# A change to a kernel

A Trainium2 kernel in raw Bass. Each change is traced through the code before it is run; then its result is given, and at the end why.

## The inputs

From the reference program:

~~~python
D_MODEL = 1024
BATCH = 1
SEQ = 256
DEPTH = 1
ATT_HEADS = 8
ATT_KV_HEADS = 2
ATT_HEAD_DIM = 64
ATT_GROUP = ATT_HEADS // ATT_KV_HEADS
WINDOW = 128
BLOCK = 128
ML_HEADS = 4
ML_HEAD_DIM = 128
ML_CHUNK = 64
CONV_WIDTH = 4
MEM_LEN = 256
X_HEADS = 4
X_HEAD_DIM = 128
N_GROUPS = 4
EXPERTS_PER_GROUP = 8
N_EXPERTS = N_GROUPS * EXPERTS_PER_GROUP
TOP_K = 2
D_EXPERT = 512
MOE_BLOCK = 128
EPS = 1e-6
ATT_Q = ATT_HEADS * ATT_HEAD_DIM
ATT_KV = ATT_KV_HEADS * ATT_HEAD_DIM
ML_W = ML_HEADS * ML_HEAD_DIM
MIX_WIDTH = ATT_Q + ML_W
IN_SPLITS = [ATT_Q, ATT_KV, ATT_KV, 2 * ML_W, ML_W, ML_W, 2 * ML_HEADS]
IN_COLS = sum(IN_SPLITS)
IN_OFFSETS = [int(v) for v in np.cumsum(IN_SPLITS)[:-1]]
DEPTH_2 = 2
N_MIXERS = 4
D_FF = 2816
REL_BUCKETS = 32
REL_MAX_DIST = 2048
REL_HEADS = 8
A_HEADS = 8
A_HEAD_DIM = D_MODEL // A_HEADS
IDX_HEADS = 8
IDX_DIM = 64
TOPK_MAX = 256
Q_BLOCK = 128
A_IN = 3 * D_MODEL + IDX_HEADS * IDX_DIM + IDX_DIM + IDX_HEADS
B_CHUNK = 128
B_GROUPS = 8
def setup_inputs(seed=0):
    out = dict(first_inputs(seed))
    for name, value in second_inputs(seed + 1).items():
        if name != "x":
            out[name + "_2"] = value
    return out
def setup_inputs(seed=0):
    import zlib
    import numpy as np
    out = dict(_drawn_inputs(seed))
    spreads = {}
    factors = {'norm_cross': 8.0,
     'norm_mem': 4.162,
     'b_router_group': 16.131,
     'b_router_expert': 4.452,
     'b_b_in_2': 4.06,
     'b_ln_g_2': 3.416,
     'b_ln_b_2': 8.0,
     'norm_ffn': 3.106,
     'b_b_sp_2': 3.334}
    for name, (base, spread) in spreads.items():
        noise = np.random.default_rng([zlib.crc32(name.encode()), seed]).standard_normal(out[name].shape)
        drawn = base * np.exp(spread * noise) if base else spread * noise
        out[name] = __import__('jax').numpy.asarray(drawn.astype(out[name].dtype))
    for name, factor in factors.items():
        out[name] = (out[name] * factor).astype(out[name].dtype)
    return out
~~~

## The kernel

This version passes the check below. Parts that the changes do not touch are left out, as marked.

~~~python
import itertools
import numpy as np
import concourse.bass as bass
from concourse import mybir
from contextlib import ExitStack
F32 = mybir.dt.float32
F32R = mybir.dt.float32r
I32 = mybir.dt.int32
ALU = mybir.AluOpType
ACT = mybir.ActivationFunctionType
AX = mybir.AxisListType
NEG = -1.0e30
# ... lines 13 to 15 left out
SPLIT = 3
PART = 2048
# ... lines 18 to 25 left out
GAIN = {"convb": 0, "convw": 8, "ffn": 40}
T = range(2)
# ... lines 28 to 60 left out
    def up(self, name):
        assert name not in self.now, name
        self.n += self.step
        self.now[name] = self.n
        return self.sem, self.step
    def at(self, name):
        assert not self.known or name in self.known, name
        return self.sem, self.known.get(name, self.step)
# ... lines 69 to 72 left out
def weight_parts():
    parts, stage = [], {}
    def cols(name, at, c0, c1):
        for k in (0, 4):
            parts.append((4, c1 - c0, [(name, at, 128 * k, c0, c1)]))
# ... lines 78 to 83 left out
    def ffn(name, i, j):
# ... lines 85 to 89 left out
    def joined(name, at, spans):
        for k in (0, 4):
            parts.append((4, sum(c1 - c0 for c0, c1 in spans), [(name, at, 128 * k, c0, c1) for c0, c1 in spans]))
# ... lines 93 to 109 left out
    stage["moe"] = len(parts)
    def both(kind, j, blocks):
        stage[kind, j] = (len(parts), len(parts) + 1)
        for r, c in blocks:
            parts.append((4, 1024, [("w_e_" + kind, (0, 2 * j + x), r, c, c + 512) for x in T]))
    rows, columns = ((0, 0), (512, 0)), ((0, 0), (0, 512))
    for j in PAIRS:
        both("gate", j, rows)
        if j:
            both("down", j - 1, columns)
        both("up", j, rows)
    both("down", 15, columns)
    ffn("f0", 0, 0)
# ... lines 123 to 131 left out
    ffn("f1", 0, 1)
    ffn("f2", 1, 0)
# ... lines 134 to 141 left out
    ffn("f3", 1, 1)
    stage["end"] = len(parts)
    return parts, stage
def packed_weights(inputs):
    out = []
    for nk, w, blocks in weight_parts()[0]:
        x = np.concatenate([inputs[name][at][r0:r0 + 128 * nk, c0:c1] for name, at, r0, c0, c1 in blocks], 1)
# ... lines 149 to 151 left out
    buffer, left, after, extra = {}, {}, {}, {}
# ... lines 153 to 159 left out
        after[j] = None
# ... lines 161 to 164 left out
PLACES = {"ua": ((5672, 4096),), "ub": ((38472, 4096),), "uc": ((42568, 4096),), "ud": ((46664, 4096),),
          "ue": ((9768, 4096),), "uf": ((13864, 2048), (50760, 2048)), "ug": ((20008, 4096),), "uh": ((24104, 4096),),
          "ui": ((28200, 4096),), "uj": ((15912, 4096),)}
OPEN = tuple(PLACES)
FILL = (("uf", 0), ("uc", 1), ("ua", 0), ("ua", 1), ("ub", 1), ("ub", 0), ("ue", 0), ("ug", 0), ("uh", 1), ("uc", 0),
        ("ud", 0), ("ud", 1), ("ue", 1), ("uf", 1), ("ug", 1), ("ui", 0), ("uh", 0), ("ui", 1), ("uj", 0), ("uj", 1))
SPLITS, LAST = ("ug", "uh", "ui"), ("ub", "ud", "uj")
STEADY = tuple(n for n in OPEN if n not in SPLITS)
RINGS = {"w0": "ua", "w1": "ua", "w2": "ue", "w3": "ue", "w4": "uf"}
def expert_places(first, n):
    at, oldest = {}, list(OPEN)
    for x in range(n):
        some = OPEN if x < n - 20 else STEADY if x < n - len(LAST) else LAST
        at[first + x] = next(p for p in oldest if p in some)
        oldest.remove(at[first + x])
        oldest.append(at[first + x])
    return at, sorted(RINGS, key=lambda p: (oldest.index(RINGS[p]), p))
# ... lines 182 to 188 stand in the diff
        self.nc, self.a, self.out = nc, a, out
        self.base = -(-nc.sbuf_base // 32) * 32
        self.signals, self.counts = {}, counts
# ... lines 192 to 194 left out
        self.first, self.memory, self.cross, self.moe, self.f0, self.A, self.f1, self.f2, self.B, self.f3, self.end = [
            Stage(make, n) for n in STAGES]
        self.rest = Stage(make, "rest")
        self.w_hi, self.w_lo, self.w_used = make("w_hi"), make("w_lo"), make("w_used")
        self.d = {n: make("d_" + n, 16) for n in LANDINGS}
        self.parts, self.at = weight_parts()
        first, f0 = self.at["moe"], self.at["f0"]
# ... lines 202 to 212 left out
        self.halved = [self.at["up", 15][1], *self.at["down", 15]]
        self.part_at = [0] + list(itertools.accumulate(128 * nk * w for nk, w, _ in self.parts))
        split = [i for i in range(len(self.parts)) if i not in self.expert]
        self.buffer, self.left, self.after, self.extra = split_plan(split, self.at["a_out"])
        for x in range(SPLIT):
            self.left[f0 + x] = max(i for i in self.expert if place[i] in SPLITS)
        at = self.place
# ... lines 220 to 225 left out
        self.ring = at("ring", 5672, RING, PART)
        self.XT = (at("XTh", 15912, 8, 256, dtype=F32R), at("XTl", 17960, 8, 256, dtype=F32R))
        self.wh = at("wh", 20008, SPLIT, PART, dtype=F32R)
        self.wl = at("wl", 26152, SPLIT, PART, dtype=F32R)
        self.PS = ctx.enter_context(nc.psum_tensor("PS", [128, 4096], F32))
        self.xn_d = nc.dram_tensor("xn_d", (256, 1024), F32, kind="Internal").ap()
        self.y_d = nc.dram_tensor("y_d", (512, 1024), F32, kind="Internal").ap()
        self.toep = nc.dram_tensor("toep", (8, 128, 512), F32, kind="Internal").ap()
        self.ident, self.iota, self.ones = [self.const(n) for n in ("ident", "iota", "ones")]
        late = self.cst[:, CONST_AT["eye"][0]:CONST_AT["eye"][0] + LATE_W]
        self.late, self.places, self.before, self.slot = late, late[:, 0:256], late[:, 256:288], late[:, 288:296]
# ... lines 237 to 253 left out
        here = self.here
        self.MT = (here("MTh", 0, 8, 256, dtype=F32R), here("MTl", 2048, 8, 256, dtype=F32R))
# ... lines 256 to 280 left out
        self.W0 = here("W0", 0, PART)
        self.xsm = here("xsm", 0, 2, 1024)
        self.PT = [here(f"PT{x}", 256 * x, 256, dtype=F32R) for x in T]
        self.sg, self.hr_ = here("sg", 512, 512), here("hrows", 1024, 512)
# ... lines 285 to 302 stand in the diff
        self.gseat = here("gseat", 20864, 32)
        self.rseat, self.most = self.gseat[:, 16:32], self.ints[:, 64:65]
        self.upper_r = at("upper_r", 4136, 2, 256, dtype=F32R)
# ... lines 306 to 308 left out
        self.od = at("od", 19496, 2, 4, 32, dtype=F32R)
# ... lines 310 to 313 left out
        self.hT = (here("hTh", 2048, 22, 256, dtype=F32R), here("hTl", 7680, 22, 256, dtype=F32R))
# ... lines 315 to 325 left out
        self.ident_r = here("ident_r", 14976, 128, dtype=F32R)
        self.mk = (here("mk0", 15104, 128, dtype=F32R), here("mk1", 15232, 256, dtype=F32R))
        self.more_a = (here("more_ah", 6144, PART, dtype=F32R), here("more_al", 8192, PART, dtype=F32R))
        self.uT, self.vv = here("uT", 0, 24, 256), here("vv", 6144, 6, 2, 512)
        self.yT = (here("yTh", 6144, 24, 256, dtype=F32R), here("yTl", 0, 24, 256, dtype=F32R))
# ... lines 331 to 336 left out
    def place(self, name, o, *dims, dtype=F32):
        n = int(np.prod(dims))
        assert self.base + 4 * (o + n) <= self.nc.sbuf_usable_end, name
        return self.nc.alloc_sbuf_tensor_at(name, [128, *dims], dtype, offset=self.base + 4 * o).ap()
    def here(self, name, o, *dims, dtype=F32):
        return self.place(name, A0 + o, *dims, dtype=dtype)
# ... lines 343 to 349 left out
    def bank(self, b, n=512, o=0):
        return self.PS[:, b * 512 + o:b * 512 + o + n]
    def gate_bank(self, m, h, c, t):
        return 4 + 2 * t + c % 2 if m is self.f0 else 4 - h + 2 * (c % 2) + t
    def col(self, name, k=0, n=1):
        o = GAIN[name] + k
        return self.gcol[:, o:o + n]
    def raw(self, i):
        n, p = self.parts[i][0] * self.parts[i][1], self.lands[i]
        return self.ring[:, int(p[1]), 0:n]
    def unit_half(self, i, h):
        own = self.units[self.lands[i]]
# ... lines 362 to 367 stand in the diff
    def part_in(self, i):
        return self.a["wt"][self.part_at[i]:self.part_at[i + 1]].rearrange("(p n) -> p n", p=128)
    def pieces(self, i):
        n, b = self.parts[i][0] * self.parts[i][1], self.buffer[i]
        both = (self.wh[:, b, :], self.wl[:, b, :]) if b < SPLIT else self.more_a
        return [x[:, 0:n] for x in both]
# ... lines 374 to 377 left out
def opened(k, place, h):
    m, c, co = k.first, k.cross, k.at["co"]
    return {"ua": ((k.w_lo.at(co - 2),), (k.w_lo.at(co - 1),)), "ub": ((m.s.at("hq1"),), (c.pe.at("xt1.1"), c.s.at("sq1"))),
            "uc": ((c.pe.at("qt1"),), (m.pe.at("ht1"), m.v.at("kc3"))), "ud": ((c.pe.at("sc1.1"),), (c.pe.at("pt1"),)),
            "ue": ((k.w_lo.at(co),), (k.w_lo.at(co + 1),)), "uf": ((k.w_lo.at(co - 3),), (c.pe.at("o1"),)),
            "ug": ((k.w_used.at(co - 1),), (k.w_used.at(co),)), "uh": ((k.w_used.at(co + 1),), (k.w_used.at(co - 1),)),
            "ui": ((k.w_used.at(co),), (k.w_used.at(co + 1),)),
# ... lines 385 to 390 stand in the diff
        for ready in opened(k, place, h):
            sp.wait_ge(*ready)
        load_half(sp, k, i, h, k.landing(i).up((i, int((place, 1 - h) in FILL[0:FILL.index((place, h))]))))
def load_part(sp, k, i):
    if i >= len(k.parts):
        return
# ... lines 397 to 403 stand in the diff
            for h in T:
                load_half(sp, k, i, h, k.landing(i).up((i, h)))
        else:
            sp.dma_start(k.units[k.lands[i]][0], k.part_in(i)).then_inc(*k.landing(i).up((i, 1)))
# ... lines 408 to 410 left out
    if i == k.at["f0"]:
        for x in T:
            sp.dma_start(k.raw(i)[:, HALVES[x]], k.part_in(i)[:, HALVES[x]]).then_inc(
                *(k.landing(i).up(i) if x else k.d["halff"].up(i)))
        return
    sp.dma_start(k.raw(i), k.part_in(i)).then_inc(*k.landing(i).up(i))
def split_hi(s, k, i):
# ... lines 418 to 421 left out
    s.wait_ge(*k.landing(i).at(i))
    s.activation(k.pieces(i)[0], k.raw(i), ACT.Copy).then_inc(*k.w_hi.up(i))
# ... lines 424 to 429 left out
HALVES = (slice(0, 1024), slice(1024, 2048))
def split_half_hi(s, k, i, x):
    s.wait_ge(*(k.landing(i).at(i) if x else k.d[f"half{i}"].at(i)))
    s.activation(k.pieces(i)[0][:, HALVES[x]], k.raw(i)[:, HALVES[x]], ACT.Copy).then_inc(
# ... lines 434 to 443 left out
def rows_of(pe, o, xt, kx, t, w, kw, c0, c1, first, final):
    return three(pe, o, [x[:, kx, 128 * t:128 * t + 128] for x in xt], [x[:, kw, c0:c1] for x in w], first, final)
# ... lines 446 to 448 left out
def add_rows(v, k, m, name, t, nn, b, scale=None):
    xv = k.X[:, t, 512 * nn:512 * nn + 512]
    if scale is None:
        v.tensor_tensor(xv, k.bank(b), xv, ALU.add).then_inc(*m.v.up(name))
    else:
        v.scalar_tensor_tensor(xv, k.bank(b), scale, xv, ALU.mult, ALU.add).then_inc(*m.v.up(name))
def entry_bank(h, t, nn):
    return h + 2 * t + nn if isinstance(h, int) else h[2 * t + nn]
def enter_half(pe, k, m, t, nn, h, xg=None):
# ... lines 458 to 461 left out
        mm = pe.transpose(k.bank(entry_bank(h, t, nn), 128, 128 * j), src[:, t, o:o + 128], k.ident)
    mm.then_inc(*m.pe.up(f"xt{t}.{nn}"))
def enter_tensor(pe, k, m, t, h, xg=None):
    for nn in T:
        enter_half(pe, k, m, t, nn, h, xg)
def enter_gain(v, k, m, t, nn, ready, landed=None, gain=None, xg=None, x=None):
# ... lines 468 to 473 left out
def enter_high(s, k, m, t, h, xt=None, halves=T):
    for nn in halves:
        s.wait_ge(*m.pe.at(f"xt{t}.{nn}"))
        s.activation((k.XT if xt is None else xt)[0][:, 4 * nn:4 * nn + 4, 128 * t:128 * t + 128],
                     k.bank(entry_bank(h, t, nn)).rearrange("p (k i) -> p k i", k=4), ACT.Copy).then_inc(
# ... lines 479 to 482 left out
def plain_half(pe, k, t, nn):
    pe.wait_ge(*k.cross.v.at(f"xx{t}.{nn}"))
    for j in range(4):
        o = 512 * nn + 128 * j
        mm = pe.transpose(k.bank(2 * t + nn, 128, 128 * j), k.X[:, t, o:o + 128], k.ident)
    mm.then_inc(*k.moe.pe.up(f"xt{t}.{nn}"))
def plain_copy(s, k, t, nn):
    s.wait_ge(*k.moe.pe.at(f"xt{t}.{nn}"))
    s.activation(k.xcol[:, 4 * nn:4 * nn + 4, 128 * t:128 * t + 128],
                 k.bank(2 * t + nn).rearrange("p (k i) -> p k i", k=4), ACT.Copy).then_inc(*k.moe.s.up(f"xc{t}.{nn}"))
def moe_squares(s, k, t):
    s.wait_ge(*k.cross.v.at(f"xx{t}.1"))
    s.activation(k.sqm, k.X[:, t, :], ACT.Square, accum_out=k.ss[:, t:t + 1]).then_inc(*k.moe.s.up(f"sq{t}"))
# ... lines 496 to 500 left out
    for nn in halves:
# ... lines 502 to 557 left out
def tail_vector(v, k, m, i, h, nxt, scale=None):
    for t in T:
        for nn in T:
            v.wait_ge(*(k.w_used.at(i) if (t, nn) == (1, 1) else m.pe.at(f"d{t}.{nn}")))
            add_rows(v, k, m, f"x{t}.{nn}", t, nn, h + 2 * t + nn, scale)
# ... lines 563 to 578 left out
def end_rows(v, k, t, c0, c1, name):
    v.wait_ge(*k.end.g.at(f"rs{t}"))
    v.tensor_scalar(k.xg_[:, t, c0:c1], k.xg_[:, t, c0:c1], k.rstd[:, t:t + 1], None, ALU.mult).then_inc(
# ... lines 582 to 592 left out
def rows_part(pe, k, i, xt, p, nparts, jobs):
    pe.wait_ge(*k.w_lo.at(i))
    w = k.weights(i)
    for b, t, c0, c1 in jobs:
        for j in range(4):
            kk = 4 * p + j
            edge = kk == 0, kk == 4 * nparts - 1
            if t is None:
                mm = cols_of(pe, k, b, xt, kk, w, j, c0, c1, *edge)
            else:
                mm = rows_of(pe, k.bank(b, c1 - c0), xt, kk, t, w, j, c0, c1, *edge)
    mm.then_inc(*k.w_used.up(i))
def columns_part(pe, k, m, i, p, xt, banks, name, past, some=range(4)):
    pe.wait_ge(*k.w_lo.at(i))
    w = k.weights(i)
    for c in some:
# ... lines 609 to 615 left out
        elif p:
# ... lines 617 to 626 left out
        pe.matmul(k.bank(b, 128), lhsT=left, rhs=right, start=True, stop=True)
def first_tensor(pe, k):
    m, PS, bank, XT, MT, M = k.first, k.PS, k.bank, k.XT, k.MT, k.memory
# ... lines 630 to 661 left out
        mm = pe.matmul(bank(3, 128, 128 * t), lhsT=k.ones, rhs=k.diag[:, t, :], start=True, stop=True)
# ... lines 663 to 677 left out
        mm = pe.transpose(bank(3, 8, 256 + 8 * t), k.gT[0:8, 128 * t:128 * t + 128], k.ident[0:8, 0:8])
# ... lines 679 to 712 left out
        mm = pe.matmul(bank(7, 128, 128 * t), lhsT=k.ones, rhs=k.diagm[:, t, :], start=True, stop=True)
# ... lines 714 to 733 left out
        mm = pe.matmul(PS[0:4, 3584:3840], lhsT=nlf[:, j, :], rhs=k.upper[:, j, :], start=False, stop=j == 1)
# ... lines 735 to 742 left out
        mm = pe.matmul(PS[:, 2048 + 256 * h:2304 + 256 * h], lhsT=k.sel[:, 128 * h:128 * h + 128], rhs=k.crow,
                       start=True, stop=True)
# ... lines 745 to 757 left out
        mm = pe.matmul(PS[:, 256 * h:256 * h + 256], lhsT=k.cv[:, h, 128:256], rhs=k.cv[:, 4 + h, :], start=True,
                       stop=True)
# ... lines 760 to 790 left out
    def out(p, t, nn, k0):
# ... lines 792 to 798 left out
        elif k0:
# ... lines 800 to 818 left out
    c = k.cross
# ... lines 820 to 822 left out
    def query(p, t):
# ... lines 824 to 832 left out
        elif p:
# ... lines 834 to 883 left out
        for nn in T:
# ... lines 885 to 897 left out
    for nn in T:
        plain_half(pe, k, 0, nn)
    last(1, 1)
def first_vector(v, k):
    m, PS, bank, XT, M, c = k.first, k.PS, k.bank, k.XT, k.memory, k.cross
# ... lines 903 to 906 left out
        for nn in T:
# ... lines 908 to 931 left out
        for nn in T:
# ... lines 933 to 1164 left out
    v.tensor_tensor(k.wrg, k.wr, wide(k.col("ffn", 0, 8), 8, 36), ALU.mult).then_inc(*k.moe.v.up("wrg"))
# ... lines 1166 to 1168 left out
    for t in T:
        for nn in T:
            v.wait_ge(*(k.w_used.at(i + 1) if t and nn else c.pe.at(f"d{t}.{nn}")))
            add_rows(v, k, c, f"xx{t}.{nn}", t, nn, 4 + 2 * t + nn)
        enter_mean(v, k, k.moe, t)
def first_scalar(s, k):
    m, PS, bank, a, XT, M, c = k.first, k.PS, k.bank, k.a, k.XT, k.memory, k.cross
# ... lines 1176 to 1192 left out
    s.activation(k.frow, PS[0:8, 3072:3584], ACT.Copy).then_inc(*m.s.up("frow"))
    split_hi(s, k, k.after[i + 1])
    for t in T:
        s.wait_ge(*m.g.at(f"rs{t}"))
        s.wait_ge(*k.w_used.at(i + 1))
        s.activation(k.vm[:, t, :], bank(4 + t), ACT.Copy, scale=k.rstd[:, t:t + 1]).then_inc(*m.s.up(f"vm{t}"))
# ... lines 1199 to 1207 left out
    s.activation(ga3, ga3, ACT.Exp, scale=-1.0).then_inc(*m.s.up("gexp"))
# ... lines 1209 to 1221 left out
    def turned(t, b, n0):
        s.wait_ge(*m.pe.at(f"pt{t}.{n0}"))
        s.activation(k.pT[:, n0:n0 + 8, :].rearrange("p a b -> p (a b)"), PS[:, 512 * b:512 * b + 1024],
                     ACT.Copy).then_inc(*m.s.up(f"pT{t}.{n0}"))
# ... lines 1226 to 1235 left out
    s.activation(k.crow, PS[0:4, 3584:3840], ACT.Copy).then_inc(*m.s.up("crow"))
# ... lines 1237 to 1243 left out
    for t in T:
        s.activation(k.om[:, t, :], bank(2 + t), ACT.Tanh, scale=k.rh[:, t:t + 1]).then_inc(*m.s.up(f"th{t}"))
# ... lines 1246 to 1248 left out
    for t in T:
# ... lines 1250 to 1254 left out
        s.activation(e4, e4, ACT.Exp, scale=-1.0).then_inc(*m.s.up(f"em{t}"))
    split_hi(s, k, k.after[i + 12])
    for n in range(3):
        s.wait_ge(*m.pe.at(f"st{n}"))
        s.activation(k.pT[:, 4 * n:4 * n + 4, :].rearrange("p a b -> p (a b)"), bank(TURNED[n]), ACT.Copy).then_inc(
            *m.s.up(f"sT{n}"))
    s.wait_ge(*M.g.at("rs1"))
    for t in T:
        s.activation(k.vc[:, t, :], bank(2 + t), ACT.Copy, scale=k.rstdm[:, t:t + 1]).then_inc(*m.s.up(f"vc{t}"))
    split_hi(s, k, k.after[i + 13])
    split_hi(s, k, k.after[i + 14])
    for t in T:
        s.wait_ge(*m.pe.at(f"at{t}"))
        s.activation(XT[0][:, 0:4, 128 * t:128 * t + 128], bank(2 + t).rearrange("p (k i) -> p k i", k=4),
                     ACT.Copy).then_inc(*m.s.up(f"ah{t}"))
# ... lines 1270 to 1278 left out
    for t in T:
        s.wait_ge(*m.pe.at(f"ht{t}"))
        s.activation(XT[0][:, 4:8, 128 * t:128 * t + 128], bank(2 + t).rearrange("p (k i) -> p k i", k=4),
                     ACT.Copy).then_inc(*m.s.up(f"hh{t}"))
# ... lines 1283 to 1289 left out
    def row(t):
        s.wait_ge(*(k.w_used.at(i + 1) if t else c.pe.at("q0")))
        s.activation(k.qrow[:, t, :], bank(t), ACT.Copy).then_inc(*c.s.up(f"q{t}"))
# ... lines 1293 to 1295 left out
    s.activation(k.upper_r, k.upper, ACT.Copy).then_inc(*k.moe.s.up("upper"))
    row(1)
    for t in T:
        for h in range(4):
# ... lines 1300 to 1302 left out
            s.activation(k.Lc[:, t, h, :], PS[:, o:o + 256], ACT.Exp, bias=k.mx[:, 4 * t + h:4 * t + h + 1],
                         scale=k.r128[:, t:t + 1], accum_out=k.dn[:, 8 + 4 * t + h:9 + 4 * t + h]).then_inc(
                *c.s.up(f"ex{t}.{h}"))
    def high(t):
        s.wait_ge(*c.pe.at(f"o{t}"))
        s.activation(XT[0][:, 0:4, 128 * t:128 * t + 128], bank(t).rearrange("p (h s) -> p h s", h=4),
                     ACT.Copy).then_inc(*c.s.up(f"oh{t}"))
    high(0)
    s.wait_ge(*c.pe.at("pt1"))
    s.activation(k.pcT[:, 1].rearrange("p a b -> p (a b)"), PS[:, 3072:4096], ACT.Copy).then_inc(*c.s.up("pT1"))
    high(1)
    moe_squares(s, k, 0)
    for nn in T:
        plain_copy(s, k, 0, nn)
def first_gpsimd(g, k):
    m, a, M, c = k.first, k.a, k.memory, k.cross
    g.dma_start(k.rtab[0:32, :], a["rel_table_2"]).then_inc(*k.d["rel"].up("rtab"))
    g.dma_start(k.hot, a["hot"][0:32]).then_inc(*k.d["rel"].up("hot"))
    g.wait_ge(*k.landing(1).at(1))
# ... lines 1322 to 1353 left out
def first_sync(sp, k):
# ... lines 1355 to 1357 left out
    for i in T:
        for x in T:
            sp.dma_start(k.raw(i)[:, HALVES[x]], k.part_in(i)[:, HALVES[x]]).then_inc(
                *(k.landing(i).up(i) if x else k.d[f"half{i}"].up(i)))
# ... lines 1362 to 1370 left out
    for i in range(5, k.at["moe"]):
        load_part(sp, k, i)
def moe_tensor(pe, k):
    m, bank = k.moe, k.bank
# ... lines 1375 to 1390 left out
    pe.wait_ge(*k.cross.v.at("xx1.1"))
    for t, nn in ((1, 0), (1, 1), (0, 1), (0, 0)):
# ... lines 1393 to 1398 left out
    pe.wait_ge(*m.v.at("both"))
    for t, j in ((0, 0), (1, 0), (1, 1)):
        mm = pe.matmul(bank(0, 32, 32 * t), lhsT=k.upper_r[:, j, 128 * t:128 * t + 128], rhs=k.both[:, j, :],
                       start=False, stop=(t, j) == (1, 1))
    mm.then_inc(*m.pe.up("ranks"))
    for j in range(2):
        mm = pe.matmul(bank(1, 32), lhsT=k.upper_r[:, 0, 128:256], rhs=k.both[:, j, :], start=j == 0, stop=j == 1)
# ... lines 1406 to 1408 left out
def tokens_in(pe, k, j):
    m, H = k.moe, k.H0 if j == 0 else k.H
# ... lines 1411 to 1419 left out
def seats_tensor(pe, k):
    m = k.moe
    pe.wait_ge(*m.v.at("Rk"))
    pe.wait_ge(*m.v.at("odp"))
    for q in range(4):
        mm = pe.matmul(k.bank(2, 16), lhsT=k.Rk[:, q, :], rhs=k.odp[:, q, :], start=q == 0, stop=q == 3)
    mm.then_inc(*m.pe.up("slots"))
    pe.wait_ge(*m.v.at("odr1"))
    pe.wait_ge(*m.v.at("odg"))
    for q in range(4):
        mm = pe.matmul(k.bank(3, 32), lhsT=k.Rk[:, q, :].bitcast(F32), rhs=k.odg[:, q, :], start=q == 0, stop=q == 3)
    mm.then_inc(*m.pe.up("gates"))
def slots_tensor(pe, k, m, od, p=""):
    pe.wait_ge(*m.v.at(p + "Rk"))
    out = k.bank(2, 2 * od.shape[3]).rearrange("p (n x) -> p n x", n=2)
    for q in range(4):
        mm = pe.matmul(out, lhsT=k.rest_Rk[:, q, :], rhs=od[:, q], start=q == 0, stop=q == 3)
    mm.then_inc(*m.pe.up(p + "slots"))
def experts_tensor(pe, k):
    m, bank = k.moe, k.bank
# ... lines 1440 to 1444 left out
    def some(i, h, b, left, first, final):
        for n in (2 * h, 2 * h + 1):
            for x in T:
                o = slice(64 * x, 64 * x + 64)
# ... lines 1449 to 1451 left out
    def product(i, b, left, first, final):
        if i in k.halved:
            pe.wait_ge(*k.d[f"end{k.halved.index(i)}"].at(i))
            some(i, 0, b, left, first, final)
            pe.wait_ge(*k.landing(i).at((i, 1)))
        else:
            pe.wait_ge(*k.landing(i).at((i, 1)))
# ... lines 1459 to 1465 stand in the diff
        for x, ready in ((0, m.s.at(f"yh{j}.{nn}")), (1, m.v.at(f"yl{j}.{nn}"))):
# ... lines 1467 to 1477 stand in the diff
            pe.wait_ge(*m.s.at(f"si{j - 1}"))
        wide_part("gate", j, 0, 0)
        if j:
# ... lines 1481 to 1483 left out
            seats_tensor(pe, k)
        wide_part("gate", j, 1, 0)
        if j:
# ... lines 1487 to 1499 stand in the diff
            tokens_in(pe, k, j + 1)
        wide_part("up", j, 1, 1)
    f, i = k.f0, k.at["f0"]
    def rows(t, k0, k1):
        for kk in range(k0, k1):
            mm = rows_of(pe, bank(k.gate_bank(f, 0, 0, t)), k.XT, kk, t, k.weights(i + kk // 4), kk % 4, 0, 512, kk == 0,
# ... lines 1506 to 1513 stand in the diff
    pe.wait_ge(*m.v.at("PT15"))
    down(15, 0)
    d = k.at["down", 15][1]
    pe.wait_ge(*k.d["end2"].at(d))
    some(d, 0, 3, k.hT_, True, True)
    combine(15, 0)
    pe.wait_ge(*k.landing(d).at((d, 1)))
# ... lines 1521 to 1524 left out
    combine(15, 1)
# ... lines 1526 to 1542 left out
def moe_vector(v, k):
    m, bank = k.moe, k.bank
    st, wk = k.st, k.wk
    v.wait_ge(*k.d["late"].at("late"))
    for t in T:
        v.wait_ge(*m.g.at(f"rs{t}"))
        v.wait_ge(*m.pe.at(("lg0", "lg")[t]))
        v.scalar_tensor_tensor(k.rt[:, t, :], bank(5 - t, 36), k.rstd[:, t:t + 1], k.brout, ALU.mult,
                               ALU.add).then_inc(*m.v.up(f"rt{t}"))
    g1, e1, g2, idx = st[:, 0:2], st[:, 2:4], st[:, 4:6], st[:, 6:8]
    gl = k.rt[:, :, 0:4]
    oh, ex = wk[:, 0, :, 0:4], k.gx
    el, o1, o2 = wk[:, 1, :, :], wk[:, 2, :, :], wk[:, 3, :, :]
    def first_hit(p, ready, vals, n, hit, best, mark=ALU.is_equal):
        io, before = [x[:, 0:n].unsqueeze(1).broadcast_to([128, 2, n]) for x in (k.iota, k.before)]
# ... lines 1558 to 1570 left out
    r4 = k.rt[:, :, 4:36].rearrange("p t (g x) -> p t g x", g=4)
# ... lines 1572 to 1575 left out
    first_hit("top", "eb", el, 32, o1, g1)
    v.wait_ge(*m.v.at("top"))
    v.scalar_tensor_tensor(el, o1, NEG, el, ALU.mult, ALU.add).then_inc(*m.v.up("el2"))
    first_hit("sec", "el2", el, 32, o2, e1)
    v.wait_ge(*m.v.at("sec"))
    v.tensor_tensor(k.both, o1, o2, ALU.add).then_inc(*m.v.up("both"))
# ... lines 1582 to 1591 left out
    for t in T:
        v.tensor_scalar(k.H0[:, t, :], k.ranks, k.rk0[:, t:t + 1], None, ALU.is_equal).then_inc(*m.v.up(f"Ha0.{t}"))
    for t in T:
        v.wait_ge(*m.v.at(f"Ha0.{t}"))
        v.scalar_tensor_tensor(k.H0[:, t, :], k.ranks, k.rk0[:, 2 + t:3 + t], k.H0[:, t, :], ALU.is_equal,
                               ALU.add).then_inc(*m.v.up(f"H0.{t}"))
# ... lines 1598 to 1600 left out
    v.tensor_tensor(k.odp, k.o12p, wide(k.slot[:, 4:8], 4, 16), ALU.mult).then_inc(*m.v.up("odp"))
# ... lines 1602 to 1612 left out
    v.tensor_tensor(k.odg[:, :, 0:16], k.o12p, wide(k.st[:, 0:4], 4, 16), ALU.mult).then_inc(*m.v.up("odg"))
    for q in T:
        v.tensor_tensor(k.odg[:, 2 * q:2 * q + 2, 16:32], k.o12p[:, 2 * q:2 * q + 2], wide(k.rstd, 2, 16),
# ... lines 1616 to 1623 left out
    n = lists.shape[1]
    v.tensor_scalar(k.none[:, 0:n], k.bank(2, n), 0.0, float(NONE), ALU.is_equal, ALU.mult).then_inc(*m.v.up(p + "none"))
    v.wait_ge(*m.v.at(p + "none"))
    v.scalar_tensor_tensor(lists, k.bank(2, n), -1.0, k.none[:, 0:n], ALU.add, ALU.add).then_inc(*m.v.up(p + "lists"))
# ... lines 1628 to 1638 stand in the diff
    if j > 1:
        v.wait_ge(*m.pe.at(f"xt{j - 1}.1g"))
    for t in T:
        v.tensor_scalar(k.H[:, t, :], k.Rk[:, t, :].bitcast(F32), k.o12p[:, t, j:j + 1], None, ALU.mult).then_inc(
            *m.v.up(f"Ha{j}.{t}"))
    for t in T:
        v.wait_ge(*m.v.at(f"Ha{j}.{t}"))
        v.scalar_tensor_tensor(k.H[:, t, :], k.Rk[:, 2 + t, :].bitcast(F32), k.o12p[:, 2 + t, j:j + 1], k.H[:, t, :],
                               ALU.mult, ALU.add).then_inc(*m.v.up(f"H{j}.{t}"))
def experts_vector(v, k):
# ... lines 1649 to 1660 stand in the diff
    v.wait_ge(*m.pe.at("gates"))
    v.tensor_copy(k.gseat, k.bank(3, 32)).then_inc(*m.v.up("gseat"))
    v.wait_ge(*m.v.at("lists"))
    v.wait_ge(*m.v.at("gseat"))
    for j in PAIRS:
        places(j)
# ... lines 1667 to 1676 stand in the diff
            v.wait_ge(*m.pe.at(f"ht{j - 1}"))
        v.scalar_tensor_tensor(k.hr_, bank(1), k.rseat[:, j:j + 1], k.sg, ALU.mult, ALU.mult).then_inc(*m.v.up(f"pr{j}"))
        if j == 15:
            v.wait_ge(*k.d["gf"].at("gf"))
# ... lines 1681 to 1683 left out
    def entered(t, nn):
        o = slice(512 * nn, 512 * nn + 512)
# ... lines 1686 to 1707 left out
def gates_vector(v, k):
    m = k.moe
# ... lines 1710 to 1722 left out
def moe_scalar(s, k):
    m, PS = k.moe, k.PS
# ... lines 1725 to 1733 left out
    seats_first(s, k, 0)
def experts_scalar(s, k):
    m, bank = k.moe, k.bank
# ... lines 1737 to 1745 stand in the diff
        if j:
            s.wait_ge(*k.w_used.at(k.at["down", j - 1][1]))
        s.activation(k.hT_.rearrange("p k i -> p (k i)"), bank(1), ACT.Copy).then_inc(*m.s.up(f"hc{j}"))
    for j in PAIRS:
# ... lines 1750 to 1754 left out
        s.activation(k.sg, bank(0), ACT.Silu, scale=k.rseat[:, j:j + 1]).then_inc(*m.s.up(f"si{j}"))
# ... lines 1756 to 1761 left out
    def residual(t, nn):
        s.wait_ge(*f.v.at(f"xg{t}.{nn}"))
        s.activation(k.X[:, t, 512 * nn:512 * nn + 512], bank(4 + 2 * t + nn), ACT.Copy).then_inc(*m.s.up(f"x{t}.{nn}"))
    def split_high(x):
        s.wait_ge(*(k.landing(a) if x else k.d["halff"]).at(a))
        s.activation(k.pieces(a)[0][:, HALVES[x]], k.raw(a)[:, HALVES[x]], ACT.Copy).then_inc(
# ... lines 1768 to 1785 left out
def moe_gpsimd(g, k):
    m = k.moe
    enter_gpsimd(g, k, m)
def experts_gpsimd(g, k):
    m = k.moe
# ... lines 1791 to 1796 left out
def rest_tensor(pe, k):
    m, bank = k.rest, k.bank
    xT = k.yr[:, 1, :]
    pe.wait_ge(*k.moe.s.at("xc0.0g"))
    pe.wait_ge(*k.moe.v.at("xc0.1g"))
    for b, e, n in ROUNDS:
# ... lines 1803 to 1806 left out
        pe.wait_ge(*k.d["rest_xg"].at(n))
        if n:
            pe.wait_ge(*k.d["rest_yd"].at(n - 1))
# ... lines 1810 to 1813 left out
        for q in T:
            for x in T:
                pe.wait_ge(*k.d["rest_w"].at((n, q, x)))
# ... lines 1817 to 1826 left out
        for x in T:
            pe.wait_ge(*k.d["rest_w"].at((n, 2, x)))
# ... lines 1829 to 1832 left out
    pe.wait_ge(*k.d["rest_yd"].at(63))
    for t in T:
        pe.wait_ge(*m.v.at(f"xy{t}.1"))
        for nn in T:
            mm = pe.matmul(bank(4 + 2 * t + nn), lhsT=k.ident, rhs=k.yy[t][:, 512 * nn:512 * nn + 512], start=False,
# ... lines 1838 to 1847 stand in the diff
        if n == 0:
            for x in T:
                v.tensor_tensor(k.od[:, x], k.wk[:, 2:4].rearrange("p q t x -> p (q t) x"),
# ... lines 1851 to 1854 left out
        elif e == 0:
            v.tensor_scalar(k.rk, k.rk, -128.0, None, ALU.add).then_inc(*m.v.up("rk1"))
        if e == 0:
            slots_ranks(v, k, m, m.v.at(f"rk{b}"), k.places[:, 1:129], k.rest_Rk, f"b{b}.")
# ... lines 1859 to 1868 left out
        v.wait_ge(*k.d["rest_yd"].at(n))
    v.wait_ge(*k.d["rest_yy"].at(3))
# ... lines 1871 to 1876 left out
def rest_scalar(s, k):
    m = k.rest
    for t in T:
        s.wait_ge(*m.v.at(f"xg{t}"))
        s.activation(k.xsm[:, t, :], k.xsm[:, t, :], ACT.Copy, scale=k.rstd[:, t:t + 1]).then_inc(*m.s.up(f"xn{t}"))
# ... lines 1882 to 1884 left out
    s.wait_ge(*k.d["rest_yd"].at(63))
    s.wait_ge(*m.pe.at("added"))
def rest_gpsimd(g, k):
# ... lines 1888 to 1895 left out
    for b, e, n in ROUNDS:
        if e == 0:
            g.wait_ge(*m.v.at(f"b{b}.lists"))
        if n:
            g.wait_ge(*k.d["rest_yd"].at(n - 1))
        g.indirect_dma_start(out=k.rest_x, out_offset=None, in_=k.xn_d,
                             in_offset=bass.IndirectOffsetOnAxis(ap=k.gix2[:, e:e + 1], axis=0), bounds_check=255,
                             oob_is_err=False).then_inc(*k.d["rest_xg"].up(n))
        g.wait_ge(*m.v.at(f"y{n}"))
        g.indirect_dma_start(out=k.y_d, out_offset=bass.IndirectOffsetOnAxis(ap=k.six2[:, e:e + 1], axis=0),
                             in_=k.yr[:, 0, :], in_offset=None, bounds_check=511,
                             oob_is_err=False).then_inc(*k.d["rest_yd"].up(n))
    g.wait_ge(*k.d["rest_yd"].at(63))
    for q in range(4):
        g.dma_start(k.yy[q], k.y_d[128 * q:128 * q + 128, :]).then_inc(*k.d["rest_yy"].up(q))
    g.wait_ge(*k.d["rest_yy"].at(3))
    g.wait_ge(*m.v.at("xy1.1"))
def rest_sync(sp, k):
    m = k.rest
    sp.wait_ge(*k.d["xn"].at("xn"))
    sp.wait_ge(*k.moe.pe.at("xt0.1g"))
    for b, e, n in ROUNDS:
        for q, name in enumerate(("gate", "up", "down")):
            for x, i in enumerate(k.at[name, e // 2]):
                if x:
                    sp.wait_ge(*m.pe.at(f"w{n}.{q}.0"))
                elif q:
                    sp.wait_ge(*m.pe.at(f"w{n}.{q - 1}.1"))
                elif n:
                    sp.wait_ge(*m.pe.at(f"w{n - 1}.2.1"))
                of = k.part_in(i).rearrange("p (k x n) -> p k x n", k=4, x=2)[:, :, e % 2, :]
# ... lines 1927 to 1932 stand in the diff
    m = k.f0
    for t in T:
        s.wait_ge(*k.moe.s.at(f"x{t}.1"))
# ... lines 1936 to 1966 left out
def ffn_tensor(pe, k, m, i, h, nxt):
# ... lines 1968 to 1976 left out
    for c in range(1, 11):
# ... lines 1978 to 1980 left out
        elif m is k.f0:
            pe.wait_ge(*k.moe.s.at("x0.1"))
            pe.wait_ge(*k.moe.s.at("x1.1"))
# ... lines 1984 to 2021 left out
def ffn_scalar(s, k, m, i, h, nxt, factor):
    def turn(c, b):
        for t in T:
            s.wait_ge(*m.pe.at(f"ht{c}.{t}"))
            s.activation(k.hT[0][:, 2 * c:2 * c + 2, 128 * t:128 * t + 128],
                         k.bank(b[t], 256).rearrange("p (k i) -> p k i", k=2), ACT.Copy).then_inc(
                *m.s.up(f"th{c}.{t}"))
    for c in range(11):
# ... lines 2030 to 2036 left out
        for t in T:
            if c >= 2:
                s.wait_ge(*m.v.at(f"pr{c - 2}.{t}"))
            s.activation(k.hs[:, 2 * (c % 2) + t, :], k.bank(k.gate_bank(m, h, c, t), 256), ACT.Silu,
                         scale=k.rstd[:, t:t + 1]).then_inc(*m.s.up(f"si{c}.{t}"))
# ... lines 2042 to 2052 left out
        for nn in range(2):
# ... lines 2054 to 2059 left out
A_HEADS = ((slice(0, 8),), (slice(0, 4), slice(4, 8)))
def a_columns(pe, k, i, p, name, past, width=128):
# ... lines 2062 to 2064 left out
    for c in range(4):
# ... lines 2066 to 2072 left out
        elif p:
            mm.then_inc(*m.pe.up(f"{name}.{c}"))
def a_tensor(pe, k, nxt):
    m, PS, XT, bank = k.A, k.PS, k.XT, k.bank
# ... lines 2077 to 2081 left out
        mm = pe.matmul(bank(3, 128, 128 * t), lhsT=k.ones, rhs=k.diag[:, t, :], start=True, stop=True)
# ... lines 2083 to 2086 left out
        mm = cols_of(pe, k, 2, XT, kk, k.weights(i + 4), kk, 0, 72, kk == 0, kk == 7)
    mm.then_inc(*k.w_used.up(i + 4))
    def index(b, t, n0, n1):
        for n in range(n0, n1):
            h = head_at(n)
            lo = 64 * (h % 2)
            mm = pe.matmul(PS[:, 512 * b + A_W[t] * (n - n0):512 * b + A_W[t] * (n - n0 + 1)],
                           lhsT=k.qi[lo:lo + 64, h // 2, 128 * t:128 * t + 128],
                           rhs=(k.ki2 if lo else k.ki)[lo:lo + 64, 0:A_W[t]], start=True, stop=True)
        mm.then_inc(*m.pe.up(f"ix{t}.{n0}"))
# ... lines 2097 to 2101 left out
        mm = pe.transpose(bank(3, 8, 8 * t), k.ki[64:72, 128 * t:128 * t + 128], k.ident[64:72, 64:72])
# ... lines 2103 to 2105 left out
    index(0, 0, 0, 8)
    a_columns(pe, k, i, 1, "q0", "qi")
    pe.wait_ge(*m.s.at("re0.0"))
    index(0, 1, 0, 4)
    a_columns(pe, k, i + 2, 0, "q1", "q0")
    pe.wait_ge(*m.v.at("wi"))
    index(2, 1, 4, 8)
# ... lines 2113 to 2164 left out
    def out(p, t):
        nn = p // 2
# ... lines 2167 to 2174 left out
        elif p % 2:
# ... lines 2176 to 2179 left out
    values(1, 2, 0, 8).then_inc(*m.pe.up("o1"))
# ... lines 2181 to 2187 left out
def a_vector(v, k, nxt):
    m, PS, XT, bank = k.A, k.PS, k.XT, k.bank
# ... lines 2190 to 2215 left out
    def index(t, n):
        h = 8 * t + head_at(n)
        if n == 0:
            v.wait_ge(*m.s.at(f"re{t}.0"))
            v.wait_ge(*m.v.at("wi"))
            v.tensor_scalar(k.sc[t], rel[t][:, 0, :], k.wi[:, h:h + 1], None, ALU.mult).then_inc(*m.v.up(f"ix{t}.0"))
            return
        if n == 4 and t:
            v.wait_ge(*m.s.at("re1.4"))
        v.wait_ge(*m.v.at(f"ix{t}.{n - 1}"))
        v.scalar_tensor_tensor(k.sc[t], rel[t][:, n, :], k.wi[:, h:h + 1], k.sc[t], ALU.mult, ALU.add).then_inc(
            *m.v.up(f"ix{t}.{n}"))
# ... lines 2228 to 2246 left out
    for n in range(8):
        index(0, n)
# ... lines 2249 to 2257 left out
    for c in range(4):
        leave("q1", c, k.qA[:, 4 + c, :], i + 3)
        index(1, c)
    split_lo(v, k, k.after[i + 3])
    for n in range(4, 8):
        index(1, n)
# ... lines 2264 to 2319 left out
    for nn in T:
# ... lines 2321 to 2335 left out
def a_scalar(s, k, nxt):
# ... lines 2337 to 2347 left out
    def turned(t, b, n0):
        s.wait_ge(*m.pe.at(f"pt{t}.{n0}"))
        s.activation(k.pa[t][:, 128 * n0:128 * n0 + 1024], PS[:, 512 * b:512 * b + 1024], ACT.Copy).then_inc(
            *m.s.up(f"pa{t}.{n0}"))
    def high(t):
        s.wait_ge(*m.pe.at(f"o{t}"))
        s.activation(XT[0][:, :, 128 * t:128 * t + 128],
                     PS[:, 1024 * t:1024 * t + 1024].rearrange("p (h s) -> p h s", h=8), ACT.Copy).then_inc(
# ... lines 2356 to 2359 left out
    s.activation(k.ident_r, k.ident, ACT.Copy).then_inc(*m.s.up("ident"))
# ... lines 2361 to 2399 left out
def b_tensor(pe, k, nxt):
    m, bank, XT = k.B, k.bank, k.XT
# ... lines 2402 to 2412 left out
        mm = pe.matmul(bank(3, 128, 128 * t), lhsT=k.ones, rhs=k.diagb[:, t, :], start=True, stop=True)
# ... lines 2414 to 2453 left out
    for p in range(9):
        if p % 2 == 0:
            pe.wait_ge(*m.v.at(f"yl{p // 2}"))
# ... lines 2457 to 2459 left out
def b_vector(v, k, nxt):
    m, bank = k.B, k.bank
# ... lines 2462 to 2521 left out
    def product(n):
        u = k.uT[:, 4 * n:4 * n + 4, :]
        v.wait_ge(*m.s.at(f"u{n}.3"))
        v.wait_ge(*m.v.at(f"g{n}.3"))
        v.tensor_tensor(u, u, k.gated[n % 2], ALU.mult).then_inc(*m.v.up(f"y{n}"))
    def low(n):
        h, l = [x[:, 4 * n:4 * n + 4, :] for x in k.yT]
        v.wait_ge(*m.s.at(f"yh{n}"))
        v.tensor_tensor(l, k.uT[:, 4 * n:4 * n + 4, :], h.bitcast(F32), ALU.subtract).then_inc(*m.v.up(f"yl{n}"))
    i += 12
    for n in range(6):
# ... lines 2533 to 2548 left out
        if n == 1:
            gate(0)
            gate(1)
            product(0)
        if n == 2:
            shift(2)
            gate(2)
            product(1)
            low(0)
        if n == 3:
            shift(3)
            gate(3)
            product(2)
            low(1)
        if n == 4:
            shift(4)
            product(3)
# ... lines 2566 to 2569 left out
            product(4)
            low(3)
    product(5)
# ... lines 2573 to 2577 left out
def b_scalar(s, k, nxt):
    m = k.B
    i = k.at["b_in"]
    for n in range(6):
# ... lines 2582 to 2586 left out
        if n == 1:
            s.wait_ge(*m.pe.at("wsum"))
            s.activation(k.wsum.rearrange("p a b -> p (a b)"), k.PS[:, 0:1024], ACT.Copy).then_inc(*m.s.up("wsum"))
# ... lines 2590 to 2596 left out
    def high(n):
        s.wait_ge(*m.v.at(f"y{n}"))
        s.activation(k.yT[0][:, 4 * n:4 * n + 4, :], k.uT[:, 4 * n:4 * n + 4, :], ACT.Copy).then_inc(*m.s.up(f"yh{n}"))
# ... lines 2600 to 2676 left out
def scalar_program(s, k):
# ... lines 2678 to 2693 left out
    for nn, total in enumerate((k.ss, k.ss2)):
        o = slice(512 * nn, 512 * nn + 512)
# ... lines 2696 to 2700 left out
    s.activation(k.xg_[:, 1, 512:1024], k.xg_[:, 1, 512:1024], ACT.Copy, scale=k.rstd[:, 1:2]).then_inc(
# ... lines 2702 to 2704 left out
def gpsimd_program(g, k):
# ... lines 2706 to 2718 left out
    load_gain(g, k, k.B, a["norm_g_2"][1, 1], k.f2.v.at("xg1.1"))
    b_gpsimd(g, k)
    enter_gpsimd(g, k, k.f3)
    load_gain(g, k, k.end, a["final_g_2"], k.f3.v.at("xg1.1"))
# ... lines 2723 to 2733 stand in the diff
        c1 = (1024, 512)[t]
        sp.wait_ge(*k.end.v.at(f"out{t}"))
        sp.dma_start(k.out[0, 128 * t:128 * t + 128, 0:c1], k.xg_[:, t, 0:c1]).then_inc(*k.d["out"].up(t))
# ... lines 2737 to 2762 left out
def kernel(**inputs):
# ... lines 2764 to 2767 left out
    arrays.update(in_cst=cst, in_hot=hot, in_zero=np.zeros((1, 1024), np.float32), in_wt=packed_weights(inputs))
    counts = {}
    for _ in range(2):
        nc = _bacc.Bacc("TRN2", target_bir_lowering=False, num_devices=1)
        a = {n[3:]: nc.dram_tensor(n, v.shape, mybir.dt.from_np(v.dtype), kind="ExternalInput").ap()
             for n, v in arrays.items()}
        out = nc.dram_tensor("out_0", (1, 256, 1024), F32, kind="ExternalOutput").ap()
# ... lines 2775 to 2777 left out
~~~

## The check

Each version is built for the chip and then run in the instruction-level simulator with its race detector on. The run must end, and the outputs must be finite and agree with the reference within bounds. A version can fail by a data race, a semaphore race, a deadlock, NaN or inf, wrong values, a read of memory that it has not written, or a refusal by the build. The simulator fills memory that was never written with NaN and refuses most reads of bytes that still belong to an earlier tile.

## Change 1, to the kernel above

~~~diff
--- before.py
+++ after.py
@@ -182,7 +182,7 @@
 STAGES = ("first", "memory", "cross", "moe", "f0", "A", "f1", "f2", "B", "f3", "end")
 LANDINGS = ("ident", "cst", "rows", "x0", "x1", "rel", "ones", "mem", "b", "toep", "sel", "gmix", "gmem", "ga", "gl", "gc", "late", "gf", "gn", "gcn", "wr", "xn", "zero", "bt", "ki",
             "wsp", "bsp", "bcol", "bv", "gain", "out", "out2", "w0", "half0", "half1", "end0", "end1", "end2", "halff", "ua", "ub", "uc", "ud", "ue", "uf", "ug", "uh", "ui", "uj", "w1", "w2", "w3", "w4",
-            "rest_xg", "rest_w", "rest_yd", "rest_yy")
+            "rest_xg", "rest_u", "rest_w", "rest_yd", "rest_yy")
 A0 = 32296
 class Kernel:
     def __init__(self, nc, ctx, a, out, counts):
@@ -285,18 +285,19 @@
         self.hT_ = here("hTs", 1536, 4, 128)
         self.sqm = here("sqm", 2048, 1024)
         self.gffn = here("gffn", 3072, 1024)
-        self.y = (here("yh", 2048, 1024, dtype=F32R), here("yl", 3072, 1024, dtype=F32R))
+        self.y = (here("yh", 2048, 512, dtype=F32R), here("yl", 2560, 512, dtype=F32R))
         self.gfin = here("gfin", 13344, 1024)
         self.Z, self.none = at("Z", 4648, 4, 32), at("none", 4912, 64)
-        self.rt, self.both = here("rt", 6080, 2, 36), at("both", 4848, 2, 32, dtype=F32R)
+        self.rt, self.both = here("rt", 1216, 2, 36), at("both", 4848, 2, 32, dtype=F32R)
         self.lists2 = at("ints2", 4976, 64, dtype=I32)
         self.six2, self.gix2 = self.lists2[:, 0:32], self.lists2[:, 32:64]
         self.wr, self.wrg_flat = here("wr", 20512, 8, 36), at("wrg", 4648, 384)
         self.wrg = self.wrg_flat[:, 0:288].rearrange("p (k n) -> p k n", n=36)
-        self.xgT = (here("xgT0", 4096, 8, 128), here("xgT1", 5120, 8, 128))
+        self.xgT = here("xgT", 3072, 8, 128)
+        self.kept = here("kept", 4096, PART)
         self.Rk, self.H = at("Rk", 4136, 4, 128, dtype=F32R), at("H", 4648, 2, 128)
-        self.rest_Rk, self.H0 = here("rest_Rk", 5120, 4, 128, dtype=F32R), here("H0", 5632, 2, 128)
-        self.odp, self.odg = here("odp", 5888, 4, 16, dtype=F32R), here("odg", 5952, 4, 32)
+        self.rest_Rk, self.H0 = here("rest_Rk", 5120, 4, 128, dtype=F32R), here("H0", 1536, 2, 128)
+        self.odp, self.odg = here("odp", 1024, 4, 16, dtype=F32R), here("odg", 1088, 4, 32)
         self.o12p = here("o12p", 20512, 4, 16)
         self.wk = here("wk", 20512, 4, 2, 32)
         self.ints, self.tok = here("ints", 20776, 72, dtype=I32), here("tok", 20848, 16)
@@ -362,6 +363,8 @@
         return own[h] if len(own) == 2 else own[0][:, PART * h:PART * h + PART]
     def expert_rows(self, i, n, x):
         o = 1024 * (n % 2) + 512 * x
+        if i == self.at["down", 15][1] and n < 2:
+            return self.kept[:, o:o + 512]
         return self.unit_half(i, n // 2)[:, o:o + 512]
     def landing(self, i):
         return self.d[self.lands[i]]
@@ -385,6 +388,9 @@
             "uj": ((k.moe.pe.at("lg"),), (k.w_used.at(co + 1),))}[place][h]
 def load_half(sp, k, i, h, signal):
     sp.dma_start(k.unit_half(i, h), k.part_in(i)[:, PART * h:PART * h + PART]).then_inc(*signal)
+def load_kept(sp, k, signal):
+    i = k.at["down", 15][1]
+    sp.dma_start(k.kept, k.part_in(i)[:, 0:PART]).then_inc(*signal)
 def fill_places(sp, k, some):
     for place, h in some:
         i = k.at["moe"] + OPEN.index(place)
@@ -397,7 +403,9 @@
     j = k.before_it[i]
     if i in k.expert:
         sp.wait_ge(*k.w_used.at(j))
-        if i in k.halved:
+        if i == k.at["down", 15][1]:
+            load_half(sp, k, i, 1, k.landing(i).up((i, 1)))
+        elif i in k.halved:
             load_half(sp, k, i, 0, k.d[f"end{k.halved.index(i)}"].up(i))
             load_half(sp, k, i, 1, k.landing(i).up((i, 1)))
         elif len(k.units[k.lands[i]]) == 2:
@@ -1459,7 +1467,7 @@
             some(i, 0, b, left, first, final)
         some(i, 1, b, left, first, final).then_inc(*k.w_used.up(i))
     def wide_part(kind, j, p, b):
-        product(k.at[kind, j][p], b, k.xgT[j % 2][:, 4 * p:4 * p + 4], p == 0, p == 1)
+        product(k.at[kind, j][p], b, k.xgT[:, 4 * p:4 * p + 4], p == 0, p == 1)
     def down(j, nn):
         product(k.at["down", j][nn], 2 + nn, k.hT_, True, True)
     def combine(j, nn):
@@ -1467,11 +1475,11 @@
             pe.wait_ge(*ready)
             for t in T:
                 mm = pe.matmul(bank(4 + 2 * t + nn), lhsT=k.PT[j % 2][:, 128 * t:128 * t + 128],
-                               rhs=k.y[x][:, 512 * nn:512 * nn + 512], start=False, stop=(j, x) == (15, 1))
+                               rhs=k.y[x], start=False, stop=(j, x) == (15, 1))
                 if (j, x) == (15, 1):
                     mm.then_inc(*m.pe.up(f"c{t}.{nn}"))
-        if j < 15 and nn:
-            mm.then_inc(*m.pe.up(f"c{j}"))
+        if j < 15:
+            mm.then_inc(*m.pe.up(f"cd{j}.{nn}"))
     for j in PAIRS:
         pe.wait_ge(*m.s.at(f"xc{j}.0g"))
         if j:
@@ -1487,13 +1495,13 @@
             pe.wait_ge(*m.s.at(f"hc{j - 1}"))
             for nn in T:
                 down(j - 1, nn)
+            pe.wait_ge(*m.v.at(f"PT{j - 1}"))
+            combine(j - 1, 0)
         wide_part("up", j, 0, 1)
         if j == 15:
             continue
         if j:
-            pe.wait_ge(*m.v.at(f"PT{j - 1}"))
-            for nn in T:
-                combine(j - 1, nn)
+            combine(j - 1, 1)
         if j < 15:
             if j == 0:
                 pe.wait_ge(*m.v.at("gseat"))
@@ -1506,8 +1514,6 @@
                          kk == 7)
         return mm
     wide_part("up", 15, 1, 1)
-    pe.wait_ge(*m.v.at("PT14"))
-    combine(14, 0)
     turn_h(15)
     combine(14, 1)
     pe.wait_ge(*m.s.at("hc15"))
@@ -1628,11 +1634,13 @@
 def seats_first(s, k, j):
     s.wait_ge(*k.moe.pe.at(f"xt{j}.0g"))
     for x in range(4):
-        one = s.activation(k.xgT[j % 2][:, x, :], k.bank(2, 128, 128 * x), ACT.Copy, scale=k.col("ffn", x))
+        one = s.activation(k.xgT[:, x, :], k.bank(2, 128, 128 * x), ACT.Copy, scale=k.col("ffn", x))
     one.then_inc(*k.moe.s.up(f"xc{j}.0g"))
 def seats_second(v, k, j):
     v.wait_ge(*k.moe.pe.at(f"xt{j}.1g"))
-    v.tensor_tensor(k.xgT[j % 2][:, 4:8, :], k.bank(3).rearrange("p (k i) -> p k i", k=4),
+    if j:
+        v.wait_ge(*k.w_used.at(k.at["up", j - 1][1]))
+    v.tensor_tensor(k.xgT[:, 4:8, :], k.bank(3).rearrange("p (k i) -> p k i", k=4),
                     wide(k.col("ffn", 4, 4), 4, 128), ALU.mult).then_inc(*k.moe.v.up(f"xc{j}.1g"))
 def tokens_out(v, k, j):
     m = k.moe
@@ -1649,12 +1657,11 @@
     m, bank = k.moe, k.bank
     def places(j):
         if j >= 2:
-            v.wait_ge(*m.pe.at(f"c{j - 2}"))
+            v.wait_ge(*m.pe.at(f"cd{j - 2}.1"))
         v.tensor_scalar(k.PT[j % 2], k.places, k.tok[:, j:j + 1], None, ALU.is_equal).then_inc(*m.v.up(f"PT{j}"))
     def low(j, nn):
-        o = slice(512 * nn, 512 * nn + 512)
         v.wait_ge(*m.s.at(f"yh{j}.{nn}"))
-        v.scalar_tensor_tensor(k.y[1][:, o], bank(2 + nn), k.gseat[:, j:j + 1], k.y[0][:, o].bitcast(F32), ALU.mult,
+        v.scalar_tensor_tensor(k.y[1], bank(2 + nn), k.gseat[:, j:j + 1], k.y[0].bitcast(F32), ALU.mult,
                                ALU.subtract).then_inc(*m.v.up(f"yl{j}.{nn}"))
     tokens_out(v, k, 1)
     slots_lists(v, k, m, k.tok)
@@ -1667,10 +1674,10 @@
         if j:
             low(j - 1, 0)
             low(j - 1, 1)
+        if j < 14:
+            tokens_out(v, k, j + 2)
         if j < 15:
             seats_second(v, k, j + 1)
-        if j < 14:
-            tokens_out(v, k, j + 2)
         v.wait_ge(*m.s.at(f"si{j}"))
         v.wait_ge(*k.w_used.at(k.at["up", j][1]))
         if j:
@@ -1737,9 +1744,11 @@
     s.wait_ge(*m.v.at("gseat"))
     def high(j, nn):
         s.wait_ge(*k.w_used.at(k.at["down", j][nn]))
-        if j:
-            s.wait_ge(*m.pe.at(f"c{j - 1}"))
-        s.activation(k.y[0][:, 512 * nn:512 * nn + 512], bank(2 + nn), ACT.Copy,
+        if j and not nn:
+            s.wait_ge(*m.pe.at(f"cd{j - 1}.1"))
+        elif nn:
+            s.wait_ge(*m.pe.at(f"cd{j}.0" if j < 15 else "c1.0"))
+        s.activation(k.y[0], bank(2 + nn), ACT.Copy,
                      scale=k.gseat[:, j:j + 1]).then_inc(*m.s.up(f"yh{j}.{nn}"))
     def turned(j):
         s.wait_ge(*m.pe.at(f"ht{j}"))
@@ -1838,10 +1847,13 @@
                            stop=False)
     mm.then_inc(*m.pe.up("added"))
     pe.wait_ge(*m.pe.at("added"))
+    pe.wait_ge(*k.d["rest_u"].at("kept"))
 def rest_vector(v, k):
     m, bank = k.rest, k.bank
     xT, odd = k.yr[:, 1, :], k.df[:, 0:4]
     v.wait_ge(*k.d["gn"].at("gn"))
+    v.wait_ge(*k.d["end2"].at(k.at["down", 15][1]))
+    v.wait_ge(*k.d["uj"].at((k.at["moe"] + OPEN.index("uj"), 1)))
     for t in T:
         v.tensor_tensor(k.xsm[:, t, :], k.X[:, t, :], k.gffn, ALU.mult).then_inc(*m.v.up(f"xg{t}"))
     for b, e, n in ROUNDS:
@@ -1927,6 +1939,8 @@
                 sp.dma_start(k.W0.rearrange("p (k n) -> p k n", k=4), of).then_inc(*k.d["rest_w"].up((n, q, x)))
     sp.wait_ge(*k.d["rest_yd"].at(63))
     sp.wait_ge(*m.v.at("xy1.1"))
+    load_half(sp, k, k.at["moe"] + OPEN.index("uj"), 1, k.d["rest_u"].up("uj"))
+    load_kept(sp, k, k.d["rest_u"].up("kept"))
 def moe_settled(eng, k):
     eng.wait_ge(*k.moe.v.at("most"))
 def moe_end_scalar(s, k):
@@ -2723,11 +2737,12 @@
     enter_gpsimd(g, k, k.end)
 def sync_program(sp, k):
     first_sync(sp, k)
-    fill_places(sp, k, FILL[:-1])
+    fill_places(sp, k, FILL)
+    sp.wait_ge(*k.cross.pe.at("o1"))
+    load_kept(sp, k, k.d["end2"].up(k.at["down", 15][1]))
     moe_settled(sp, k)
     with sp.If(sp.value_load(k.most[0:1, :]) > SEATS):
         rest_sync(sp, k)
-    fill_places(sp, k, FILL[-1:])
     for i in range(k.at["moe"] + len(OPEN), len(k.parts)):
         load_part(sp, k, i)
     for t in T:
~~~

### Trace

1. The diff, in order.
- LANDINGS gains "rest_u".
- `y` shrinks to two 512-word buffers, at A0+2048 and A0+2560.
- `rt` goes to 1216, `odp` to 1024, `odg` to 1088, `H0` to 1536.
- `xgT` becomes one buffer at 3072..4096. `kept` is new at 4096..6144.
- `expert_rows` sends half 0 of the last down part to `kept`. `load_kept` fills it and `load_part` loads only half 1.
- PE: `xgT` loses `j % 2`, `rhs=k.y[x]`, signals `cd{j}.{nn}` replace `c{j}`, and `combine(j-1, 0)` moves ahead of `up j` part 0.
- Vector: `seats_second` waits for `up j-1` and moves behind `tokens_out`; `low` loses its slice; `places` waits `cd{j-2}.1`.
- Scalar: `high` has new waits.
- The rest branch waits for `end2` and `uj`, then reloads uj half 1 and `kept`.
- Sync: all of FILL and `kept` load before the `If`.

2. Layout. `kept` is absolute 36392..38440 and `ub` begins at 38472, so they are disjoint. `y` is 2048..3072, `xgT` 3072..4096, `kept` 4096..6144: no mutual overlap. `odp` 1024..1088, `odg` 1088..1216, `rt` 1216..1288 and `H0` 1536..1792 are disjoint among themselves. They overlap `hrows` (1024..1536) and `hTs` (1536..2048). The highest address does not grow.

3. Can `hr_` overwrite `odg` before the gates matmul reads it? `pr0` is written after `v.wait_ge(*k.w_used.at(k.at["up", j][1]))`, and `seats_tensor` stands before `up 0` in the PE program. The Trainium skill (TensorE) says matmuls start and complete in program order, so `odg` has been read. `H0` is read by tokens for j=0. `hT_` is first written after `ht0`, later on the same PE stream. Both close.

4. Single `xgT`, first half. Gate part 0 and up part 0 read `[0:4]`. `seats_first(j+1)` waits `xt{j+1}.0g`, raised in `tokens_in(pe, k, j + 1)`, which follows `wide_part("up", j, 0, 1)`. For j=0, 7 and 14 the reads of `up j` part 0 are complete before the write.

5. Second half. `up j` part 1 comes after `tokens_in`, so the token signal alone would not protect it. The new line waits `k.w_used.at(k.at["up", j - 1][1])`; called with j+1 it names `up j` part 1. For argument 1 that is `up 0`, for 15 it is `up 14`. Argument 0 has no earlier reader. Could the wait cycle? PE reaches `up j` part 1 after `combine(j-1, 1)`, which needs `yl{j-1}.1`. Vector has issued both `low` calls and `tokens_out(j+2)` before this wait. `tokens_out(j+2)` waits `xt{j+1}.1g`, produced before `up j` part 1. No cycle.

6. Half-size `y`, middle trip j=7. `high(6,0)` waits `cd5.1`, then `low(6,0)` waits `yh6.0`, then PE runs `combine(6,0)` and raises `cd6.0`. `high(6,1)` waits `cd6.0` before rewriting `y[0]`; `low(6,1)` follows `yh6.1` and so also follows both reads of `combine(6,0)`. `combine(6,1)` raises `cd6.1`, which frees `y` for pair 7 and PT slot 0 for `places(8)`. Each signal is on the final matmul of its combine, x=1 and t=1.

7. Does the moved combine deadlock? PE runs down 6 both halves, then `combine(6,0)`. It needs `PT6`, set in an earlier vector trip, and `yl6.0`. Scalar's `high(6,1)` now needs `combine(6,0)`, ahead of `up 7` part 0, and no PE work beyond that. Vector calls `low` before waiting `si7`. The placement of `high` within the scalar loop is left out; the printed functions show no backward dependency from `combine(6,0)`.

8. Last trip. j=15 runs down 14, `combine(14,0)`, `up 15` part 0, then `continue`. After the loop come `up 15` part 1, `turn_h(15)`, `combine(14,1)`, the wait on `hc15` and down 15. `high(15,0)` waits `cd14.1`. `high(15,1)` waits `c1.0`, raised in `combine(15,0)` at t=1, before `combine(15,1)`. No combine is lost or doubled. Accumulator banks 4 to 7 keep `start=False`, and the closing `stop` is unchanged.

9. PSUM. Down writes banks 2 and 3, combine writes 4 and 6 for nn=0 and 5 and 7 for nn=1. `tokens_in` reuses 2 and 3 after `combine(j-1,1)`, which waited for `yh` and `yl` of both halves. Bank × quadrant conflicts do not arise.

10. `kept`. Writer: `sp.dma_start(k.kept, ...)` on `end2`, named `k.at["down", 15][1]`. Reader: `pe.wait_ge(*k.d["end2"].at(d))` with that same d, then `some(d, 0, 3, ...)`. `expert_rows` offsets 0..2047 for n=0,1 match PART columns. Half 1 still lands on the unit and is waited by `(d, 1)`. `halved` index 2 no longer loads end2 in `load_part`, so there is one increment. What earlier tensors occupy 4096..6144 is partly left out; the load waits for `cross.pe o1`. `rt`, `odp`, `odg`, `H0` and `xgT` have all been moved out. Later, f0's `hT` covers `kept`, but its chunks depend on PE work after down 15.

11. `fill_places(sp, k, FILL)` loads uj half 1 before the branch. Its gate `k.w_used.at(co + 1)` is the last read of cross's `XT`. The old call used the same gate after the branch. In the rest branch vector now waits for that landing before its first write, and `sp` restores both regions after `xy1.1`; PE waits "kept", the second of two increments on `rest_u`, so both have landed.

12. The rest branch, `rest_Rk` at 5120..5632: it lies in `kept`, but the reload covers that. `gffn` at 3072..4096 now coincides with `xgT`. `rest_tensor` waits `xc0.0g` and `xc0.1g`, so pair 0's `xgT` is written before the branch work, and `rest_vector` reads `k.gffn`. One of the two contents must be lost if the branch runs. `W0` at 0..2048 also covers `odp`, harmful if that was written earlier. The `gffn` load lines are left out, and the branch runs only when `most > SEATS`. The inputs have 512 choices over 32 experts, 16 on average, while each expert has a 64-column half of a pair. The printed inputs do not settle whether one expert exceeds its seats.

13. Weighing. On the ordinary path every reuse closes. The riskiest new access is the second-half write of single `xgT`, closed by `v.wait_ge(*k.w_used.at(k.at["up", j - 1][1]))`. The `gffn` and `xgT` overlap is one real defect, which would give wrong values (or a race with the load) only with more tokens on an expert than seats. With 64 seats against a mean of 16 that is less likely than not, so the forecast is a pass with reserve.

Verdict before the run: it passes the check (chance of passing: 66 in 100).

### Result

The version passed the check.

## Why change 1 passed

A near version failed with a data race:

~~~text
RaceCondition: Single-core race (core 0)
WRITE(kept_124) without proper synchronization with prior op READ(rt_118) which is DVE instruction #230, but this WRITE is only synchronized with DVE instructions through #225. The current op is SDMA packets on HWDGE queue of SP (qSPDynamicHW) engines 0,1,2,3,4,5,6,7,8,9,10,11,12,13,14,15 (#53 on engine 0).
Prior Instruction I-12353 : DVE TensorTensor wait:S[s_moe_vector]>=6 out=[dt.float32@wk_132_set:[[256, 128], [32, 2], [1, 4]]] in=[dt.float32@rt_118_set:[[72, 128], [36, 2], [1, 4]], dt.float32@small_54_set+192:[[512, 128], [1, 2], [0, 4]]] op=AluOpType.is_equal  update:S[s_moe_vector]++1
[cut]
~~~

From that version to this one:

~~~diff
--- before.py
+++ after.py
@@ -289,5 +289,5 @@
         self.gfin = here("gfin", 13344, 1024)
         self.Z, self.none = at("Z", 4648, 4, 32), at("none", 4912, 64)
-        self.rt, self.both = here("rt", 6080, 2, 36), at("both", 4848, 2, 32, dtype=F32R)
+        self.rt, self.both = here("rt", 1216, 2, 36), at("both", 4848, 2, 32, dtype=F32R)
         self.lists2 = at("ints2", 4976, 64, dtype=I32)
         self.six2, self.gix2 = self.lists2[:, 0:32], self.lists2[:, 32:64]
~~~

The easiest place to break is the early load of `kept`. `here("kept", 4096, PART)` covers A0+4096 to 6144. `sync_program` fills it after `sp.wait_ge(*k.cross.pe.at("o1"))`, before `moe_settled`. The gates of `FILL` stand ahead of it, the latest printed one being `k.moe.pe.at("lg")`, but the routing arithmetic on `rt` follows `lg`, so none of these waits orders the load behind it.

The near version differs in one line. There `rt` stood at 6080 with 2 × 36 = 72 words, so 6080 to 6152, and 64 of them lay inside `kept`. Its message names that pair: the SP DMA `WRITE(kept_124)` against `READ(rt_118)`, DVE instruction #230, while the DMA was ordered only through #225.

In this version `here("rt", 1216, 2, 36)` covers 1216 to 1288, below `kept`. `H0`, `odp` and `odg`, formerly at 5632, 5888 and 5952, also moved below it, and the two old `xgT` buffers (4096 to 6144) became one at 3072. Here disjoint addresses remove the need.

`rest_Rk` still overlaps, but `rest_vector` waits for `end2`, and `load_kept` in `rest_sync` refills the bytes afterwards. The second half of the single `xgT` is kept right by `v.wait_ge(*k.w_used.at(k.at["up", j - 1][1]))`, the half-size `y` by the `cd{j}.{nn}` waits in `high` (`c1.0` for the last pair).

On a chip. No chip run of this version is shown, and a pass in the simulator leaves that open.

The trace in hindsight. The forecast was right. Step 10 decided it: it lists `rt`, `odp`, `odg`, `H0` and `xgT` as moved out of 4096 to 6144, where the load is gated by `o1` (and, in SP program order, by the gates of `FILL`, which the step does not mention). It did not spell out that the old `rt` would have raced. Step 9's "read only 2 or 3" rests on the left-out scalar order, since Silu reads `bank(0)`; that bank is outside 4 to 7 anyway. Step 13's "one real defect": `gffn` and `xgT` do share 3072 to 4096, in the passing version too, though the load is left out. Its "64 seats" is inferred, as `SEATS` is not printed. The pass settles the `xgT`, `y` and `kept` orders on the simulated path; whether the rest branch ran is not shown.

To carry over. When a load is moved ahead of a phase into a region carved from old buffers, list every tensor whose word range meets the new one, partial overlaps at the edge included, and check that each is moved away or that a wait orders the load behind its last read and write; a tensor written after the load, like `rest_Rk`, has to be ordered behind the load instead, with the bytes refilled if they are still to be read.
